# Reordering the second layer's attention steps and moving the differential-head normalisation into the attention tail

A Trainium2 kernel in raw Bass, reviewed for correctness before it was run.

## The reference

~~~python
import math
import jax, jax.numpy as jnp
from jax import lax
import numpy as np
D_MODEL = 1024
BATCH = 1
SEQ = 256
DEPTH = 2
DEC_BATCH = 1
DEC_SEQ = 32
PAST_LEN = 256
CHUNK = 64
Q_BLOCK = 128
N_A_LAYERS = DEPTH // 2
N_B_LAYERS = DEPTH - N_A_LAYERS
MLA_HEADS = 12
QK_NOPE_DIM = 64
QK_ROPE_DIM = 32
V_HEAD_DIM = 64
Q_LORA = 384
KV_LORA = 256
ROPE_BASE = 10000.0
DIFF_HEADS = 6
DIFF_DIM = 64
MEM_LEN = 256
MEM_HEADS = 4
MEM_DIM = 64
MEM_WIDTH = MEM_HEADS * MEM_DIM
MAIN_WIDTH = MLA_HEADS * V_HEAD_DIM
MIX_WIDTH = MAIN_WIDTH + MEM_WIDTH
A_IN = Q_LORA + KV_LORA + QK_ROPE_DIM + MEM_WIDTH
B_Q = DIFF_HEADS * 2 * DIFF_DIM
B_IN = B_Q + MEM_WIDTH
B_V = DIFF_HEADS * 2 * DIFF_DIM
NUM_BUCKETS = 32
MAX_DISTANCE = 128
N_EXPERTS = 16
N_GROUPS = 4
EXPERTS_PER_GROUP = N_EXPERTS // N_GROUPS
TOP_K = 2
D_EXPERT = 512
DN_ALPHA = (2 * DEPTH) ** 0.25
DN_BETA = (8 * DEPTH) ** -0.25
EPS = 1e-6
kernel_name = 'yoco_mla_diffattn_grouped_moe_stream_step'
def layernorm(x, g, b):
    xf = x.astype(jnp.float32)
    mu = jnp.mean(xf, -1, keepdims=True)
    var = jnp.mean(jnp.square(xf - mu), -1, keepdims=True)
    return ((xf - mu) * lax.rsqrt(var + EPS) * g.astype(jnp.float32) + b.astype(jnp.float32)).astype(x.dtype)
def rmsnorm(x, g):
    xf = x.astype(jnp.float32)
    return (xf * lax.rsqrt(jnp.mean(jnp.square(xf), -1, keepdims=True) + EPS) * g.astype(jnp.float32)).astype(x.dtype)
def rope(x, pos):
    half = x.shape[-1] // 2
    inv_freq = jnp.power(ROPE_BASE, -jnp.arange(half, dtype=jnp.float32) / half)
    ang = pos.astype(jnp.float32)[:, None] * inv_freq
    ang = ang.reshape((1, pos.shape[0]) + (1,) * (x.ndim - 3) + (half,))
    cos, sin = jnp.cos(ang).astype(x.dtype), jnp.sin(ang).astype(x.dtype)
    x1, x2 = x[..., :half], x[..., half:]
    return jnp.concatenate([x1 * cos - x2 * sin, x1 * sin + x2 * cos], -1)
def chunk_mask(q_pos, k_pos):
    return (k_pos[None, :] // CHUNK) <= (q_pos[:, None] // CHUNK)
def masked_softmax(logits, mask):
    return jax.nn.softmax(jnp.where(mask, logits.astype(jnp.float32), -jnp.inf), axis=-1)
def rel_bucket(rel):
    half = NUM_BUCKETS // 2
    max_exact = half // 2
    n = jnp.abs(rel)
    large = max_exact + (jnp.log(jnp.maximum(n, max_exact).astype(jnp.float32) / max_exact)
                         / math.log(MAX_DISTANCE / max_exact) * (half - max_exact)).astype(jnp.int32)
    large = jnp.minimum(large, half - 1)
    return jnp.where(rel > 0, half, 0) + jnp.where(n < max_exact, n, large)
def sweep_queries(fn, qs, q_pos):
    n = q_pos.shape[0]
    if n <= Q_BLOCK or n % Q_BLOCK:
        return fn(qs, q_pos)
    nb = n // Q_BLOCK
    qs_b = tuple(jnp.swapaxes(q.reshape((q.shape[0], nb, Q_BLOCK) + q.shape[2:]), 0, 1) for q in qs)
    out = lax.map(lambda a: fn(a[0], a[1]), (qs_b, q_pos.reshape(nb, Q_BLOCK)))
    out = jnp.swapaxes(out, 0, 1)
    return out.reshape((out.shape[0], n) + out.shape[3:])
def mla_attention(c_q, c_kv, k_pe, q_pos, k_pos, q_norm_g, w_uq, w_ukv):
    b, s, _ = c_q.shape
    q = (rmsnorm(c_q, q_norm_g) @ w_uq).reshape(b, s, MLA_HEADS, QK_NOPE_DIM + QK_ROPE_DIM)
    q_nope, q_pe = q[..., :QK_NOPE_DIM], rope(q[..., QK_NOPE_DIM:], q_pos)
    kv = (c_kv @ w_ukv).reshape(b, c_kv.shape[1], MLA_HEADS, QK_NOPE_DIM + V_HEAD_DIM)
    k_nope, v = kv[..., :QK_NOPE_DIM], kv[..., QK_NOPE_DIM:]
    scale = (QK_NOPE_DIM + QK_ROPE_DIM) ** -0.5
    def block(qs, qp):
        qn, qr = qs
        logits = jnp.einsum('bqhd,bkhd->bhqk', qn, k_nope) + jnp.einsum('bqhr,bkr->bhqk', qr, k_pe)
        probs = masked_softmax(logits * scale, chunk_mask(qp, k_pos))
        return jnp.einsum('bhqk,bkhd->bqhd', probs.astype(v.dtype), v)
    o = sweep_queries(block, (q_nope, q_pe), q_pos)
    return o.reshape(b, s, MAIN_WIDTH)
def diff_attention(q, k, v, q_pos, k_pos, lq1, lk1, lq2, lk2, norm_g, rel_bias, layer):
    b, s = q.shape[:2]
    lam_init = 0.8 - 0.6 * math.exp(-0.3 * layer)
    lam = (jnp.exp(jnp.sum(lq1.astype(jnp.float32) * lk1.astype(jnp.float32)))
           - jnp.exp(jnp.sum(lq2.astype(jnp.float32) * lk2.astype(jnp.float32))) + lam_init)
    scale = DIFF_DIM ** -0.5
    def block(qs, qp):
        (qb,) = qs
        logits = jnp.einsum('bqhmd,bkhmd->bhmqk', qb, k).astype(jnp.float32) * scale
        bias = rel_bias[rel_bucket(k_pos[None, :] - qp[:, None])]
        logits = logits + jnp.transpose(bias, (2, 0, 1))[None, :, None].astype(jnp.float32)
        probs = masked_softmax(logits, chunk_mask(qp, k_pos))
        attn = probs[:, :, 0] - lam * probs[:, :, 1]
        return jnp.einsum('bhqk,bkhe->bqhe', attn.astype(v.dtype), v)
    o = sweep_queries(block, (q,), q_pos)
    o = rmsnorm(o, norm_g) * (1.0 - lam_init)
    return o.reshape(b, s, B_V)
def memory_attention(q, mem_k, mem_v):
    b, s, _ = q.shape
    q = q.reshape(b, s, MEM_HEADS, MEM_DIM)
    logits = jnp.einsum('bqhd,bmhd->bhqm', q, mem_k).astype(jnp.float32) * MEM_DIM ** -0.5
    probs = jax.nn.softmax(logits, axis=-1)
    return jnp.einsum('bhqm,bmhd->bqhd', probs.astype(mem_v.dtype), mem_v).reshape(b, s, MEM_WIDTH)
def grouped_moe(x, router_w, router_bias, w_gate, w_up, w_down):
    b, s, d = x.shape
    t = x.reshape(b * s, d)
    n_tok = t.shape[0]
    scores = jax.nn.sigmoid((t @ router_w).astype(jnp.float32))
    biased = (scores + router_bias.astype(jnp.float32)).reshape(n_tok, N_GROUPS, EXPERTS_PER_GROUP)
    group_score = jnp.sum(lax.top_k(biased, TOP_K)[0], -1)
    _, g_sel = lax.top_k(group_score, 1)
    g_idx = jnp.broadcast_to(g_sel[:, :, None], (n_tok, 1, EXPERTS_PER_GROUP))
    in_group = jnp.take_along_axis(biased, g_idx, axis=1)[:, 0]
    _, local = lax.top_k(in_group, TOP_K)
    e_idx = g_sel * EXPERTS_PER_GROUP + local
    w = jnp.take_along_axis(scores, e_idx, axis=1)
    w = w / jnp.sum(w, -1, keepdims=True)
    gate = jnp.sum(jax.nn.one_hot(e_idx, N_EXPERTS, dtype=jnp.float32) * w[..., None], axis=1).astype(x.dtype)
    y = jnp.zeros_like(t)
    for e in range(N_EXPERTS):
        h = jax.nn.silu(t @ w_gate[e]) * (t @ w_up[e])
        y = y + gate[:, e:e + 1] * (h @ w_down[e])
    return y.reshape(b, s, d)
def trunk(x, pos, k_pos, mem_k, mem_v, past, p):
    b, s, _ = x.shape
    new_ckv, new_kpe = [], []
    shared = None
    for l in range(DEPTH):
        if l < N_A_LAYERS:
            h = x @ p['w_in_a'][l]
            c_q, c_kv, k_r, q_m = jnp.split(h, [Q_LORA, Q_LORA + KV_LORA, Q_LORA + KV_LORA + QK_ROPE_DIM], axis=-1)
            c_kv = rmsnorm(c_kv, p['kv_norm_g'][l])
            k_pe = rope(k_r, pos)
            new_ckv.append(c_kv)
            new_kpe.append(k_pe)
            if past is not None:
                c_kv = jnp.concatenate([past['ckv'][l], c_kv], axis=1)
                k_pe = jnp.concatenate([past['kpe'][l], k_pe], axis=1)
            o_main = mla_attention(c_q, c_kv, k_pe, pos, k_pos, p['q_norm_g'][l], p['w_uq'][l], p['w_ukv'][l])
        else:
            j = l - N_A_LAYERS
            if shared is None:
                kv = x @ p['w_kv_shared']
                dk = kv[..., :B_Q].reshape(b, s, DIFF_HEADS, 2, DIFF_DIM)
                dv = kv[..., B_Q:].reshape(b, s, DIFF_HEADS, 2 * DIFF_DIM)
                new_dk, new_dv = dk, dv
                if past is not None:
                    dk = jnp.concatenate([past['dk'], dk], axis=1)
                    dv = jnp.concatenate([past['dv'], dv], axis=1)
                shared = (dk, dv)
            h = x @ p['w_in_b'][j]
            q_d = h[..., :B_Q].reshape(b, s, DIFF_HEADS, 2, DIFF_DIM)
            q_m = h[..., B_Q:]
            o_main = diff_attention(q_d, shared[0], shared[1], pos, k_pos,
                                    p['lambda_q1'][j], p['lambda_k1'][j], p['lambda_q2'][j], p['lambda_k2'][j],
                                    p['diff_norm_g'][j], p['rel_bias'], l)
        o_mem = memory_attention(q_m, mem_k[l], mem_v[l])
        mix = jnp.concatenate([o_main, o_mem], axis=-1) @ p['w_out'][l]
        x = layernorm(DN_ALPHA * x + mix, p['ln1_g'][l], p['ln1_b'][l])
        ffn = grouped_moe(x, p['router_w'], p['router_bias'],
                          p['expert_w_gate'][l], p['expert_w_up'][l], p['expert_w_down'][l])
        x = layernorm(DN_ALPHA * x + ffn, p['ln2_g'][l], p['ln2_b'][l])
    return x, jnp.stack(new_ckv), jnp.stack(new_kpe), new_dk, new_dv
def setup_inputs(seed: int = 0) -> dict:
    key = jax.random.key(seed)
    ks = iter(jax.random.split(key, 40))
    d = D_MODEL
    def nrm(shape, scale=1.0):
        return jax.random.normal(next(ks), shape, jnp.float32) * scale
    def gain(shape):
        return 1.0 + nrm(shape, 0.01)
    ukv_col_scale = jnp.concatenate([jnp.ones((QK_NOPE_DIM,), jnp.float32),
                                     jnp.full((V_HEAD_DIM,), DN_BETA, jnp.float32)])
    inputs = {}
    inputs['x_prompt'] = nrm((BATCH, SEQ, d))
    inputs['x_sample'] = nrm((DEC_BATCH, DEC_SEQ, d))
    inputs['cache_mla_ckv'] = nrm((N_A_LAYERS, DEC_BATCH, PAST_LEN, KV_LORA))
    inputs['cache_mla_kpe'] = nrm((N_A_LAYERS, DEC_BATCH, PAST_LEN, QK_ROPE_DIM))
    inputs['cache_diff_k'] = nrm((DEC_BATCH, PAST_LEN, DIFF_HEADS, 2, DIFF_DIM))
    inputs['cache_diff_v'] = nrm((DEC_BATCH, PAST_LEN, DIFF_HEADS, 2 * DIFF_DIM), DN_BETA)
    inputs['cache_mem_k'] = nrm((DEPTH, DEC_BATCH, MEM_LEN, MEM_HEADS, MEM_DIM))
    inputs['cache_mem_v'] = nrm((DEPTH, DEC_BATCH, MEM_LEN, MEM_HEADS, MEM_DIM), DN_BETA)
    inputs['mem_prompt'] = nrm((BATCH, MEM_LEN, d))
    inputs['w_in_a'] = nrm((N_A_LAYERS, d, A_IN), d ** -0.5)
    inputs['q_norm_g'] = gain((N_A_LAYERS, Q_LORA))
    inputs['kv_norm_g'] = gain((N_A_LAYERS, KV_LORA))
    inputs['w_uq'] = nrm((N_A_LAYERS, Q_LORA, MLA_HEADS * (QK_NOPE_DIM + QK_ROPE_DIM)), Q_LORA ** -0.5)
    inputs['w_ukv'] = (nrm((N_A_LAYERS, KV_LORA, MLA_HEADS, QK_NOPE_DIM + V_HEAD_DIM), KV_LORA ** -0.5)
                       * ukv_col_scale).reshape(N_A_LAYERS, KV_LORA, MLA_HEADS * (QK_NOPE_DIM + V_HEAD_DIM))
    inputs['w_in_b'] = nrm((N_B_LAYERS, d, B_IN), d ** -0.5)
    inputs['w_kv_shared'] = jnp.concatenate([nrm((d, B_Q), d ** -0.5), nrm((d, B_V), d ** -0.5 * DN_BETA)], axis=-1)
    inputs['lambda_q1'] = nrm((N_B_LAYERS, DIFF_DIM), 0.1)
    inputs['lambda_k1'] = nrm((N_B_LAYERS, DIFF_DIM), 0.1)
    inputs['lambda_q2'] = nrm((N_B_LAYERS, DIFF_DIM), 0.1)
    inputs['lambda_k2'] = nrm((N_B_LAYERS, DIFF_DIM), 0.1)
    inputs['diff_norm_g'] = gain((N_B_LAYERS, 2 * DIFF_DIM))
    inputs['rel_bias'] = nrm((NUM_BUCKETS, DIFF_HEADS), 0.5)
    inputs['w_mem_kv'] = jnp.concatenate([nrm((DEPTH, d, MEM_WIDTH), d ** -0.5),
                                          nrm((DEPTH, d, MEM_WIDTH), d ** -0.5 * DN_BETA)], axis=-1)
    inputs['w_out'] = nrm((DEPTH, MIX_WIDTH, d), MIX_WIDTH ** -0.5 * DN_BETA)
    inputs['ln1_g'] = gain((DEPTH, d))
    inputs['ln1_b'] = nrm((DEPTH, d), 0.01)
    inputs['ln2_g'] = gain((DEPTH, d))
    inputs['ln2_b'] = nrm((DEPTH, d), 0.01)
    inputs['router_w'] = nrm((d, N_EXPERTS), d ** -0.5)
    inputs['router_bias'] = nrm((N_EXPERTS,), 0.01)
    inputs['expert_w_gate'] = nrm((DEPTH, N_EXPERTS, d, D_EXPERT), d ** -0.5)
    inputs['expert_w_up'] = nrm((DEPTH, N_EXPERTS, d, D_EXPERT), d ** -0.5)
    inputs['expert_w_down'] = nrm((DEPTH, N_EXPERTS, D_EXPERT, d), D_EXPERT ** -0.5 * DN_BETA)
    return inputs
def reference(x_prompt, x_sample, cache_mla_ckv, cache_mla_kpe, cache_diff_k, cache_diff_v, cache_mem_k, cache_mem_v,
              mem_prompt, w_in_a, q_norm_g, kv_norm_g, w_uq, w_ukv, w_in_b, w_kv_shared,
              lambda_q1, lambda_k1, lambda_q2, lambda_k2, diff_norm_g, rel_bias, w_mem_kv, w_out,
              ln1_g, ln1_b, ln2_g, ln2_b, router_w, router_bias, expert_w_gate, expert_w_up, expert_w_down):
    p = dict(w_in_a=w_in_a, q_norm_g=q_norm_g, kv_norm_g=kv_norm_g, w_uq=w_uq, w_ukv=w_ukv, w_in_b=w_in_b,
             w_kv_shared=w_kv_shared, lambda_q1=lambda_q1, lambda_k1=lambda_k1, lambda_q2=lambda_q2,
             lambda_k2=lambda_k2, diff_norm_g=diff_norm_g, rel_bias=rel_bias, w_out=w_out,
             ln1_g=ln1_g, ln1_b=ln1_b, ln2_g=ln2_g, ln2_b=ln2_b, router_w=router_w, router_bias=router_bias,
             expert_w_gate=expert_w_gate, expert_w_up=expert_w_up, expert_w_down=expert_w_down)
    b_p, s_p, _ = x_prompt.shape
    mem_kv = jnp.einsum('bmd,ldf->lbmf', mem_prompt, w_mem_kv)
    mem_k_p = mem_kv[..., :MEM_WIDTH].reshape(DEPTH, b_p, MEM_LEN, MEM_HEADS, MEM_DIM)
    mem_v_p = mem_kv[..., MEM_WIDTH:].reshape(DEPTH, b_p, MEM_LEN, MEM_HEADS, MEM_DIM)
    pos_p = jnp.arange(s_p, dtype=jnp.int32)
    y_prompt, ckv_p, kpe_p, dk_p, dv_p = trunk(x_prompt, pos_p, pos_p, mem_k_p, mem_v_p, None, p)
    n_new = x_sample.shape[1]
    n_past = cache_mla_ckv.shape[2]
    pos_s = n_past + jnp.arange(n_new, dtype=jnp.int32)
    k_pos_s = jnp.arange(n_past + n_new, dtype=jnp.int32)
    past = dict(ckv=cache_mla_ckv, kpe=cache_mla_kpe, dk=cache_diff_k, dv=cache_diff_v)
    y_sample, ckv_s, kpe_s, dk_s, dv_s = trunk(x_sample, pos_s, k_pos_s, cache_mem_k, cache_mem_v, past, p)
    return (y_prompt, y_sample, ckv_p, kpe_p, dk_p, dv_p, mem_k_p, mem_v_p, ckv_s, kpe_s, dk_s, dv_s)
_drawn_inputs = setup_inputs
def setup_inputs(seed=0):
    import zlib
    import numpy as np
    out = dict(_drawn_inputs(seed))
    spreads = {}
    factors = {'q_norm_g': 8.0,
     'kv_norm_g': 3.029,
     'ln2_g': 3.093,
     'cache_diff_k': 8.0,
     'cache_diff_v': 8.0,
     'lambda_q1': 3.213,
     'lambda_k1': 4.796,
     'lambda_q2': 4.804,
     'lambda_k2': 4.822,
     'diff_norm_g': 59.441,
     'ln2_b': 4.492}
    for name, (base, spread) in spreads.items():
        noise = np.random.default_rng([zlib.crc32(name.encode()), seed]).standard_normal(out[name].shape)
        drawn = base * np.exp(spread * noise) if base else spread * noise
        out[name] = __import__('jax').numpy.asarray(drawn.astype(out[name].dtype))
    for name, factor in factors.items():
        out[name] = (out[name] * factor).astype(out[name].dtype)
    return out
~~~

## The kernel before

This version passed the check below.

Parts that the change does not touch are left out, as marked.

~~~python
import math
from contextlib import ExitStack
import numpy as np
import concourse.bass as bass
from concourse import mybir
F32 = mybir.dt.float32
I32 = mybir.dt.int32
BF16 = mybir.dt.bfloat16
U32 = mybir.dt.uint32
ALU = mybir.AluOpType
ACT = mybir.ActivationFunctionType
AX = mybir.AxisListType
D = 1024
SEQ, DEC, PAST, MEM = 256, 32, 256, 256
NT = SEQ + DEC
NK = SEQ + PAST + DEC
DEPTH = 2
CHUNK = 64
P = 128
KC = D // P
AH, NOPE, ROPE, VD = 12, 64, 32, 64
QKD = NOPE + ROPE
QL, KVL = 384, 256
BH, BD = 6, 64
BQ = BH * 2 * BD
MH, MD = 4, 64
MW = MH * MD
MAIN = AH * VD
KVQ = (KVL + ROPE) // 4
A_IN = QL + KVL + ROPE + MW
NE, NG, EPG, FE = 16, 4, 4, 512
CAP = 64
PASSES = -(-NT // CAP)
PACK = 2 * NT
XGW = PACK + CAP
ROWS = NE * CAP
PAIR = (False, True)
PAIR_ROW = ROWS - 2 * CAP
ALPHA = (2 * DEPTH) ** 0.25
EPS = 1e-6
MASKED = -1e30
LAM_INIT = 0.8 - 0.6 * math.exp(-0.3 * 1)
TOKS = [(0, P), (P, P), (2 * P, DEC)]
KEYS = [(0, P), (P, P), (2 * P, P), (3 * P, P), (4 * P, DEC)]
SAMPLE_KEY = SEQ
NSK = PAST + DEC
BIAS_D0 = SEQ + DEC - 1
BIAS_W = BIAS_D0 + P
BIAS_ROWS = P + 2
CONST = {}
# ... lines 51 to 55 left out
CONST_W = _at
# ... lines 57 to 86 left out
def encoder_step(nc, ins, outs):
    ctx = ExitStack()
    with ctx:
        def sem(name):
            return ctx.enter_context(nc.semaphore(name))
        ARENA = 53000
        arena = ctx.enter_context(nc.sbuf_tensor("arena", [P, ARENA], F32))
# ... lines 94 to 106 left out
        SLOT = 4096
# ... lines 108 to 128 left out
        flag = ctx.enter_context(nc.sbuf_tensor("flag", [1, 1], I32))
        starts = ctx.enter_context(nc.sbuf_tensor("starts", [1, PASSES * NE], I32))
        out_row = ctx.enter_context(nc.sbuf_tensor("out_row", [P, 2 * 3], U32))
        sort_row = ctx.enter_context(nc.sbuf_tensor("sort_row", [P, 2 * 3], U32))
# ... lines 133 to 136 left out
        Z = base.at
# ... lines 138 to 233 left out
        bank = [ctx.enter_context(nc.psum_tensor(f"bank{i}", [P, 512], F32)) for i in range(8)]
        bias_dram = nc.dram_tensor("bias_rows", (BH, BIAS_ROWS, BIAS_W), F32, kind="Internal").ap()
        x_dram = nc.dram_tensor("sorted_rows", (PACK, D), F32, kind="Internal").ap()
        y_dram = nc.dram_tensor("expert_rows", (PASSES * ROWS, D), F32, kind="Internal").ap()
# ... lines 238 to 276 left out
        OV = ("ov_w", "ov_xg", "ov_gu", "ov_sig", "ov_h", "ov_ht", "ov_htc", "ov_y", "ov_yc", "ov_st", "ov_dve")
        ov = [{n: sem(f"{n}_{l}") for n in OV} for l in range(DEPTH)]
        out_mem = sem("out_mem"); out_kv = sem("out_kv"); out_dk = sem("out_dk"); out_y = sem("out_y")
        RING0, RING = 5, 3
        diff_jobs = [n + str(h) for h in range(BH) for n in ("qd", "kt")]
        diff_jobs = diff_jobs[0:6] + ["qm0"] + diff_jobs[6:8] + ["kts"] + diff_jobs[8:] + ["qm1"]
        stages = [
            ("memx", "av" * 2), ("x0", "vavav"), ("bias", "v"), ("memkv", "av"), ("memt0", "av"),
            ("ckv", "aaa"), ("cq", "aaa"), ("qm", "aa"), ("cqss", "a"), ("ckvt", "vav"), ("kpet", "vv"),
            ("v0", "av" * 4 + "v"),
# ... lines 287 to 293 left out
        job0, order, job_bank = {}, "", []
        for name, who in stages:
            job0[name] = len(order)
            order += who
            for n in range(job0[name], len(order)):
                job_bank.append(6 + n % 2 if name in diff_jobs else RING0 if name == "kvs" else RING0 + n % RING)
        def emptied(n):
            return evac[order[n]], order[:n + 1].count(order[n])
        def ring_bank(n):
            return bank[job_bank[n]]
        def bank_free(n):
            m = max((i for i in range(n) if job_bank[i] == job_bank[n]), default=None)
            return None if m is None else emptied(m)
        def mine(name, who):
            a = job0[name]
            s = dict(stages)[name]
            return [(k, a + k) for k in range(len(s)) if s[k] == who]
        def job_end(name):
            return job0[name] + len(dict(stages)[name])
        steps = [[("mp", h) for h in range(MH)] + [("ms", 0)]
                 + [s for g in range(3) for s in [("ap", 4 * g + k) for k in range(4)] + [("as", g)]],
                 [("dp", 0), ("dp", 1), ("dp", 2), ("mp", 0), ("dp", 3), ("ds", 0), ("mp", 1), ("dp", 4), ("dp", 5), ("ds", 1),
                  ("ds", 2), ("mp", 2), ("mp", 3), ("ms", 0)]]
        beside = {0: ("qd0", "kt0"), 1: ("qd1", "kt1"), 2: ("qd2", "kt2"), 3: ("qm0",), 4: ("qd3", "kt3", "kts"),
                  6: ("qd4", "kt4"), 7: ("qd5", "kt5"), 9: ("qm1",)}
        SEGS = {"mp": [(0, 256), (256, 512)], "ap": [(0, 128), (128, 384)], "dp": [(0, 128), (128, 384)]}
        BLOCKS = {"mp": [(0, 0, 0), (0, 1, 128), (1, 0, 256), (1, 1, 384)],
                  "ap": [(0, 0, 0), (1, 0, 128), (1, 1, 256)], "dp": [(0, 0, 0), (1, 0, 128), (1, 1, 256)]}
        NS = [len(s) for s in steps]
        def s_bank(l, n, m=0):
            return bank[(0, 1, 4)[n % 3] if l == 0 else ((0, 1), (4, 5))[m][n % 2]]
        WARM = ([128] * 6, [0] * 6)
        T_LAG, O_LAG = 2, 3
        w_mem = [ring[i][:, :].rearrange("p (k f) -> p k f", k=KC) for i in (0, 2)]
        mem_in1 = ring[3][:, 0:2 * D].rearrange("p (t d) -> p t d", t=2)
        mem_feat1 = ring[3][:, 2 * D:4 * D].rearrange("p (k m) -> p k m", k=KC)
        w_ina = [ring[2 + i][:, 0:4 * A_IN].rearrange("p (k f) -> p k f", k=4) for i in range(2)]
        w_uq = ring[4][:, 0:3 * AH * QKD].rearrange("p (k f) -> p k f", k=3)
        w_q = arena[:, 0:3 * AH * P].rearrange("p (k h f) -> p k h f", k=3, h=AH)
        w_ukv = ring[5][:, 0:2 * AH * 128].rearrange("p (k f) -> p k f", k=2)
        w_out = [ring[2 + i][:, :].rearrange("p (k f) -> p k f", k=4) for i in range(2)]
        w_kvs = [ring[i][:, :].rearrange("p (k f) -> p k f", k=KC) for i in (5, 2, 3)]
        w_inb = [ring[i][:, :].rearrange("p (k f) -> p k f", k=4) for i in (0, 1)]
        gu = [arena[:, 2 * j * SLOT:2 * (j + 1) * SLOT].rearrange("p (u k f) -> p u k f", u=2, k=KC) for j in range(2)]
        ups = [gu[0], gu_one, gu[1]]
        dn = [v.rearrange("p (h c n) -> p h c n", h=2, c=2) for v in (ring[4][:, :], ring[5][:, :], dn_one)]
# ... lines 340 to 362 left out
        ROW_BLOCKS = [(P * b, min(P, PACK - P * b)) for b in range(-(-PACK // P))]
        turns = [(b, k0) for b in range(len(ROW_BLOCKS)) for k0 in (0, 4)]
        TURNS = len(turns)
# ... lines 366 to 375 left out
        class Own:
            def __init__(self, eng, own):
                self.eng, self.own, self.n, self.last = eng, own, {}, None
            def __call__(self, ins, s=None):
# ... lines 380 to 382 left out
                self.last = (s, self.n[s.name])
            def settle(self):
                self.eng.wait_ge(*self.last)
        @block.sync
        def _(sp):
# ... lines 388 to 407 left out
            sp.dma_start(g_kv, ins["kv_norm_g"][0].partition_broadcast(P)).then_inc(small_in, 16)
            sp.dma_start(g_diff, ins["diff_norm_g"][0].partition_broadcast(P)).then_inc(small_in, 16)
            for i, name in enumerate(("lambda_q1", "lambda_k1", "lambda_q2", "lambda_k2")):
                sp.dma_start(lam_rows[:, i, :], ins[name][0].partition_broadcast(P)).then_inc(lam_in, 16)
# ... lines 412 to 428 left out
            def load_down(l, e, j, s):
                src = ins["expert_w_down"][l].rearrange("e (h p c) n -> e p h c n", h=2, c=2)
                for h in range(2):
                    sp.dma_start(dn[j][:, h], src[bass.ds(e, 1), :, h].rearrange("o p c n -> (o p) c n")).then_inc(s, 16)
            def experts(l, before_gu0, before_down, before_gu1):
                sp.wait_ge(proj_ready, job_end(before_gu0))
# ... lines 435 to 440 left out
                if l == 0:
                    load_down(0, 1, 1, dn_in[1])
                sp.wait_ge(o_ready, sum(NS[:l + 1]))
                load_up(l, 1, ups[1], up_in[1])
                if l == 1:
# ... lines 446 to 494 left out
            flat = bias_dram.rearrange("h r w -> h (r w)")
            def skewed(first_query, heads, rows, cols):
                a = BIAS_D0 - first_query
                v = flat[heads, a:a + P * (BIAS_W - 1)].rearrange("h (q w) -> q h w", w=BIAS_W - 1)
                return v[0:rows, :, 0:cols]
            sp.dma_start(bias_p[:, :, 0:P], skewed(0, slice(0, BH), P, P)).then_inc(bias_p_in, 16)
            sp.dma_start(bias_p[:, :, P:3 * P], skewed(P, slice(0, BH), P, 2 * P)).then_inc(bias_p_in, 16)
            for j in range(4):
                sp.dma_start(bias_s[32 * j:32 * j + 32], skewed(SEQ, slice(j // 2, BH, 2), DEC, NSK)).then_inc(bias_p_in, 16)
            half_loads("out1", ins["w_out"][1], "kvs")
            for n in (job0["kvs1"] + 1, job0["kvs1"] + 2, job0["kvs"]):
# ... lines 506 to 533 left out
        def _(pe):
# ... lines 535 to 561 left out
            def attention(l):
                s0 = sum(NS[:l])
                def scores(n):
# ... lines 565 to 567 left out
                    if l == 1 and n >= 2:
                        pe.wait_ge(stats_ready if steps[1][n - 2][0] in ("dp", "ds") else exp_done, s0 + n - 1)
                    b = s_bank(l, n)
                    if kind in ("mp", "ms"):
# ... lines 572 to 904 left out
            b = fill("bias")
            mm(b[0:BH, 0:BIAS_W], rel_tab[0:32, :], onehot[0:32, :], start=True, stop=True).then_inc(proj_ready, 1)
            pe.wait_ge(w_in["mem0"], 16)
            for n in range(2):
# ... lines 909 to 1043 left out
        def _(ac):
# ... lines 1045 to 1099 left out
            def attention(l):
                s0 = sum(NS[:l])
                def exps(n):
# ... lines 1103 to 1108 left out
                    if kind in ("mp", "ap"):
                        for i, (a, z) in enumerate(SEGS[kind]):
                            last = f(p[:, a:z], b[:, a:z], ACT.Exp, bias=neg_max[:, n % 3, i:i + 1],
                                     accum_out=row_sum[:, n % 3, i:i + 1])
                            if i == 0:
                                own(last)
                    elif kind == "dp":
                        for m in range(2):
                            for i, (a, z) in enumerate(SEGS[kind]):
                                c = 2 * i + m
                                last = f(prob1[:, n % 3, m, a:z], prob1[:, n % 3, m, a:z], ACT.Exp,
                                         bias=neg_max[:, n % 3, c:c + 1], accum_out=row_sum[:, n % 3, c:c + 1])
                                if (m, i) != (1, 1):
                                    own(last)
                    else:
                        nk = MEM if kind == "ms" else NSK
                        src = p[:, 0:nk] if kind == "ds" else b[:, 0:nk]
                        last = f(p[:, 0:nk], src, ACT.Exp, bias=neg_max[:, n % 3, 0:1],
                                 accum_out=row_sum[:, n % 3, 0:1])
                    own(last, exp_done)
                def turned(n):
                    kind, h = steps[l][n]
                    ac.wait_ge(pt_ready, s0 + n + 1)
                    pt = (prob_t if l == 0 else prob1_t)[:, n % 2, :]
                    w = {"mp": 512, "ap": 384, "dp": 384}.get(kind, 2 * P)
                    last = nc.scalar.copy(pt[:, 0:w], bank[2][:, 0:w])
                    if kind in ("as", "ds"):
                        own(last)
                        last = nc.scalar.copy(pt[0:DEC, 2 * P:3 * P], bank[2][0:DEC, 2 * P:3 * P])
                    own(last, pt_copied)
                def squares(n):
                    kind, h = steps[l][n]
                    if kind == "dp":
                        ac.wait_ge(o_ready, s0 + n + 1)
                        for t in range(2):
                            own(nc.scalar.mul(mix[:, t, P * h:P * h + P], bank[3][:, P * t:P * t + P],
                                              row_inv[:, n % 3, 2 * t:2 * t + 1]), o_copied if t else None)
                    ac.wait_ge(o_copied, s0 + n + 1)
                    for rows, t, hd in ([(P, 0, h), (P, 1, h)] if kind == "dp" else [(DEC, 2, 2 * h), (DEC, 2, 2 * h + 1)]):
                        own.settle()
                        own(f(sq_tmp[0:rows, :], mix[0:rows, t, P * hd:P * hd + P], ACT.Square,
                              accum_out=head_ss[0:rows, t, hd:hd + 1]))
                def new_queries(n):
                    for name in beside.get(n, ()):
                        for k, b in jobs(name):
                            dst = qd_feat if name[1] == "d" else qm1_feat
                            out_of(nc.scalar.mul(dst[:, int(name[2]), :], b[:, 0:NT], BD ** -0.5))
                if l == 1:
                    new_queries(0)
                for n in range(NS[l] + O_LAG):
                    if l == 0 and n < NS[0] and n >= 5 and (n - 5) % 5 == 0:
                        keys_queries((n - 5) // 5)
                    if l == 1 and n < NS[l]:
                        exps(n)
                        new_queries(n + 1)
                    if 0 <= n - T_LAG < NS[l]:
                        turned(n - T_LAG)
                    if l == 0 and n < NS[l]:
                        exps(n)
                    if n >= O_LAG and steps[l][n - O_LAG][0] in ("dp", "ds"):
                        squares(n - O_LAG)
            def keys_queries(g):
                for k, b in jobs(f"kq{g}"):
                    own(nc.scalar.copy(k_feat[0:NOPE, g % 2, k, 0:NK // 2], b[0:NOPE, 0:NK // 2]))
                    out_of(nc.scalar.copy(k_feat[0:NOPE, g % 2, k + 1, 0:NK // 2], b[NOPE:P, 0:NK // 2]))
            def root(n, t):
                ac.wait_ge(var_ready, ln_at(n, t))
                own(f(rstd[:, t, :], mean_var[:, t, 1:2], ACT.Sqrt, bias=eps_col, scale=1.0), var_root)
            def new_kv(t):
                for c, b in jobs(f"kvs{t}"):
                    moves = kvs_moves(t, c, b)
                    if c:
                        ac.wait_ge(ln_done, 6)
                    for d, s in moves[:-1]:
                        own(nc.scalar.copy(d, s))
                    out_of(nc.scalar.copy(*moves[-1]))
            def act_expert(j):
                return f(act[:, j, :], bank[j][:, 0:256], ACT.Exp, scale=-1.0)
            def fill_xg(j, at):
                at = ac.value_load(starts[0:1, at], min_val=0, max_val=PACK)
                return nc.scalar.copy(xg[:, j], xs[:, bass.ds(at, CAP), :].rearrange("p s k -> p k s"))
            def experts(l):
                def take(e):
# ... lines 1192 to 1238 left out
                with ac.If(more > 0):
# ... lines 1240 to 1242 left out
                    with ac.Fori(0, NE) as e:
                        with ac.Fori(0, PASSES - 1) as q:
                            n = (PASSES - 1) * e + q
                            fill_xg(0, bass.ds(NE * q + NE + e, 1)).then_inc(o["ov_xg"], 1)
                            ac.wait_ge(o["ov_gu"], n + 1)
                            act_expert(0).then_inc(o["ov_sig"], 1)
# ... lines 1249 to 1251 left out
                            for c in range(2):
                                ac.dma_start(y_dram[bass.ds(CAP * e + ROWS * q + ROWS, CAP), 512 * c:512 * c + 512],
                                             y_out[64 * c:64 * c + 64, 0, :]).then_inc(o["ov_st"], 16)
                            ac.wait_ge(o["ov_st"], 32 * n + 32)
            def after_attention(l):
# ... lines 1257 to 1265 left out
                ac.wait_ge(logits_ready, l + 1)
                own(f(r_exp[:, 0:2 * NE], bank[0][:, 0:2 * NE], ACT.Exp, scale=-1.0))
                own(f(r_exp[0:DEC, 2 * NE:3 * NE], bank[0][0:DEC, 2 * NE:3 * NE], ACT.Exp, scale=-1.0), logits_taken)
                experts(l)
                if l == 0:
                    copies("memx1", mem_dst(mem_feat1))
                memkv1 = jobs("memkv1")
                for t in range(3):
                    if l == 0 and t == 1:
                        copies("x2a", feat_dst)
                    root(2 * l + 1, t)
                    if l == 0 and t < 2:
                        k, b = next(memkv1)
                        own(nc.scalar.copy(mem_raw1[:, 0, k, :], b[:, 0:MW]))
                        out_of(nc.scalar.copy(mem_v1[:, k, :], b[:, MW:2 * MW]))
            attention(0)
            after_attention(0)
            new_kv(0)
            copies("x2b", lambda k, b: feat_dst(k + 2, b))
            new_kv(1)
            for k, b in jobs("memt1"):
                out_of(nc.scalar.copy(mem_kt1[:, k].rearrange("p c m -> p (c m)"), b[:, :]))
            copies("x2c", lambda k, b: feat_dst(k + 4, b))
            ac.wait_ge(out_mem, 64)
            ac.wait_ge(ss_ready, 1)
            attention(1)
            own.settle()
            own(f(head_ss[:, :, :], head_ss[:, :, :], ACT.Sqrt, bias=eps_col, scale=1.0 / (2 * BD)), ss_root)
            after_attention(1)
        @block.vector
        def _(ve):
            own = Own(ve, dve_own)
            V = nc.vector
            tt, ts, stt, red = V.tensor_tensor, V.tensor_scalar, V.scalar_tensor_tensor, V.tensor_reduce
            def step(ins, s=None):
                own(ins, s)
                own.settle()
            def jobs(name):
                for k, n in mine(name, "v"):
                    ve.wait_ge(proj_ready, n + 1)
                    yield k, ring_bank(n)
            def out_of(ins):
                own(ins, evac["v"])
            def copies(name, dst):
                for k, b in jobs(name):
                    d, s = dst(k, b)
                    out_of(V.tensor_copy(d, s))
            def feat_dst(k, b):
                if k == 4:
# ... lines 1315 to 1324 left out
            copies("x0", feat_dst)
            copies("bias", lambda k, b: (bias_row[0:BH, :], b[0:BH, 0:BIAS_W]))
            copies("memkv", lambda k, b: (mem_k0[:, k, :], b[:, :]))
            ve.wait_ge(evac["a"], order[:job0["memkv"] + 1].count("a"))
            own.settle()
            own(V.tensor_copy(mem_v, mem_k0[:, :, MW:2 * MW]))
            copies("memt0", lambda k, b: (mem_kt[:, k].rearrange("p c m -> p (c m)"), b[:, :]))
# ... lines 1332 to 1337 left out
            ve.wait_ge(kv_root, 1)
            step(V.reciprocal(row_sum[:, 1, 0:3], row_sum[:, 1, 0:3]))
            for t in range(3):
                own(stt(ckv_new[:, t, 0:KVL], ckv_raw[:, t, 0:KVL], row_sum[:, 1, t:t + 1], g_kv, ALU.mult, ALU.mult))
            cos = cst("cost").rearrange("p (t f) -> p t f", t=3)
            sin = cst("sint").rearrange("p (t f) -> p t f", t=3)
# ... lines 1344 to 1385 left out
            def attention(l):
                s0 = sum(NS[:l])
                def stats(n):
                    kind, h = steps[l][n]
# ... lines 1390 to 1392 left out
                    if kind == "ap":
                        step(V.memset(b[0:CHUNK, :].rearrange("p (q k) -> p q k", q=2)[:, :, CHUNK:P], MASKED))
                    if kind in ("ap", "mp"):
                        for i, (a, z) in enumerate(SEGS[kind]):
                            own(red(nm[:, i:i + 1], b[:, a:z], AX.X, ALU.max, negate=True),
                                stats_ready if i else None)
                    elif kind == "dp":
                        ve.wait_ge(pt_ready, s0 + n - 2)
                        for m in range(2):
                            own(tt(prob1[:, n % 3, m, :], s_bank(l, n, m)[:, 0:384], bias_p[:, h, :], ALU.add))
                        own.settle()
                        for i, (a, z) in enumerate(SEGS[kind]):
                            own(red(nm[:, 2 * i:2 * i + 2], prob1[:, n % 3, :, a:z], AX.X, ALU.max, negate=True),
                                stats_ready if i else None)
                    elif kind == "ds":
                        ve.wait_ge(pt_ready, s0 + n - 2)
                        p = prob1[:, n % 3].rearrange("p a b -> p (a b)")[:, 0:NSK]
                        step(tt(p, b[:, 0:NSK], bias_s[:, h, :], ALU.add))
                        own(red(nm[:, 0:1], p, AX.X, ALU.max, negate=True), stats_ready)
                    else:
                        nk = MEM if kind == "ms" else NSK
                        own(red(nm[:, 0:1], b[:, 0:nk], AX.X, ALU.max, negate=True), stats_ready)
                def post(n):
                    kind, h = steps[l][n]
                    own.settle()
                    ve.wait_ge(exp_done, s0 + n + 1)
                    if n >= 3 and steps[l][n - 3][0] == "dp":
                        ve.wait_ge(o_copied, s0 + n - 2)
                    rs, ri = row_sum[:, n % 3, :], row_inv[:, n % 3, :]
                    if kind in ("mp", "ap"):
                        own(V.reciprocal(ri[:, 0:2], rs[:, 0:2]), probs_ready)
                        return
                    p = prob[:, n % 2, :] if l == 0 else prob1[:, n % 3].rearrange("p a b -> p (a b)")
                    if kind == "dp":
                        step(V.reciprocal(ri[:, 0:4], rs[:, 0:4]))
                        step(stt(ri[:, 1:4:2], ri[:, 1:4:2], lam_s[:, 5:6], rs[:, 0:4:2], ALU.mult, ALU.mult))
                        for i, (a, z) in enumerate(SEGS[kind]):
                            own(stt(prob1[:, n % 3, 0, a:z], prob1[:, n % 3, 1, a:z], ri[:, 2 * i + 1:2 * i + 2],
                                    prob1[:, n % 3, 0, a:z], ALU.mult, ALU.add), probs_ready if i else None)
                        return
                    nk = MEM if kind == "ms" else NSK
                    step(V.reciprocal(ri[:, 0:1], rs[:, 0:1]))
                    if kind == "ds":
                        step(tt(ri[:, 0:1], ri[:, 0:1], map_coef, ALU.mult))
                    own(ts(p[:, 0:nk], p[:, 0:nk], ri[:, 0:1], None, ALU.mult), probs_ready)
                def outputs(n):
                    kind, h = steps[l][n]
                    if kind == "dp":
                        return
                    ve.wait_ge(o_ready, s0 + n + 1)
                    b = bank[3]
                    if kind in ("mp", "ap"):
                        c = (MAIN if kind == "mp" else 0) + 64 * h
                        own(tt(mix[:, 0:2, c:c + 64], b[:, 0:P].rearrange("p (q d) -> p q d", q=2),
                               row_inv[:, n % 3, 0:2].unsqueeze(2).broadcast_to([P, 2, 64]), ALU.mult), o_copied)
                    elif kind == "ds":
                        for j in range(2):
                            own(V.tensor_copy(mix[0:DEC, 2, 256 * h + P * j:256 * h + P * (j + 1)],
                                              b[DEC * j:DEC * (j + 1), 0:P]), o_copied if j else None)
                    else:
                        c = MAIN if kind == "ms" else 256 * h
                        for j in range(4):
                            own(V.tensor_copy(mix[0:DEC, 2, c + 64 * j:c + 64 * (j + 1)], b[DEC * j:DEC * (j + 1), 0:64]),
                                o_copied if j == 3 else None)
                def new_keys(n):
                    for name in beside.get(n, ()):
                        for k, b in jobs(name):
                            if name == "kts":
                                out_of(V.tensor_copy(kd_feat[:, :, 512:NK],
                                                     b[:, 0:BH * DEC].rearrange("p (h n) -> p h n", n=DEC)))
                            else:
                                out_of(V.tensor_copy(kd_feat[:, int(name[2]), 0:512], b[:, :]))
                if l == 0:
                    ve.wait_ge(out_mem, 32)
                else:
                    new_keys(0)
                for n in range(NS[l] + O_LAG):
                    if l == 0 and n < NS[0] and n >= 5 and (n - 5) % 5 == 0:
                        if n == 5:
                            ve.wait_ge(kpe_spread, 1)
                            ve.wait_ge(bias_out, 16)
                        keys_queries((n - 5) // 5)
                    if n < NS[l]:
                        stats(n)
                    if 1 <= n <= NS[l]:
                        post(n - 1)
                    if l == 1:
                        new_keys(n + 1)
                    if n >= O_LAG:
                        outputs(n - O_LAG)
            def new_kv(t):
                for c, b in jobs(f"kvs{t}"):
                    moves = kvs_moves(t, c, b)
                    for d, s in moves[:-1]:
                        own(V.tensor_copy(d, s))
                    out_of(V.tensor_copy(*moves[-1]))
            def ln_half(t, c):
                own(V.bn_stats(bn[:, t, 6 * c:6 * c + 6], x_tok[:, t, 512 * c:512 * c + 512]))
            def ln_stats(n, t):
                own.settle()
                step(V.bn_aggr(mean_var[:, t, :], bn[:, t, :]), var_ready)
                x = x_tok[:, t, :]
                ve.wait_ge(ln_in, 32 * (n + 1))
                own(stt(x, x, mean_var[:, t, 0:1], (ln1_par, ln2_par)[n % 2][:, 0, :], ALU.subtract, ALU.mult))
            def ln_finish(n, t):
                ve.wait_ge(var_root, ln_at(n, t))
                step(V.reciprocal(rstd[:, t, :], rstd[:, t, :]))
                x = x_tok[:, t, :]
                own(stt(x, x, rstd[:, t, :], (ln1_par, ln2_par)[n % 2][:, 1, :], ALU.mult, ALU.add), ln_done)
            def route(l):
                for_rows = lambda v: v.rearrange("p (g e) -> p g e", e=EPG)
                ve.wait_ge(logits_taken, l + 1)
                step(ts(score, r_exp, 1.0, None, ALU.add))
                step(V.reciprocal(score, score))
                step(tt(biased.rearrange("p (t e) -> p t e", e=NE), score.rearrange("p (t e) -> p t e", e=NE),
                        router_b.unsqueeze(1).broadcast_to([P, 3, NE]), ALU.add))
# ... lines 1509 to 1518 left out
                ranks(biased, 12, gt, eq, rank)
                step(stt(best, rank, 2.0, biased, ALU.is_lt, ALU.mult))
                step(red(gsum, for_rows(best), AX.X, ALU.add))
                ranks(gsum, 3, ggt, geq, gsel)
                step(ts(gsel, gsel, 0.5, None, ALU.is_lt))
                for s in range(2):
                    own(stt(for_rows(sel[:, s, :]), for_rows(rank), float(s), gsel.unsqueeze(2).broadcast_to([P, 12, 4]),
                            ALU.is_equal, ALU.mult))
                own.settle()
                step(tt(sel_any, sel[:, 0, :], sel[:, 1, :], ALU.add), sel_ready)
                def chosen(src, out):
# ... lines 1530 to 1532 left out
                step(tt(w_sum, w_ab[:, 0, :], w_ab[:, 1, :], ALU.add))
                step(V.reciprocal(w_sum, w_sum))
                for s in range(2):
                    own(tt(gates[:, s, :], w_ab[:, s, :], w_sum, ALU.mult))
# ... lines 1537 to 1569 left out
            def hidden(j, s, n, signal):
                ts(act[:, j, :], act[:, j, :], 1.0, None, ALU.add).then_inc(s, 1)
                ve.wait_ge(s, n + 1)
                V.reciprocal(act[:, j, :], act[:, j, :]).then_inc(s, 1)
                ve.wait_ge(s, n + 2)
                tt(act[:, j, :], act[:, j, :], bank[j][:, 0:256], ALU.mult).then_inc(s, 1)
# ... lines 1576 to 1637 left out
            def after_attention(l):
# ... lines 1639 to 1665 left out
                def combine(t):
                    n = TOKS[t][1]
                    if PAIR[l]:
                        ve.wait_ge(tile_ready, 3 * pairs(l) + t + 1)
                        sums = [sum_bank(t, c)[0:n, :] for c in range(2)]
                        for c in range(2):
                            own(V.bn_stats(bn[0:n, t, 6 * c:6 * c + 6], sums[c]))
                        own.settle()
                        step(V.bn_aggr(mean_var[0:n, t, :], bn[0:n, t, :]), var_ready)
                        ve.wait_ge(ln_in, 32 * (2 * l + 2))
                        for c in range(2):
                            own(stt(x_tok[0:n, t, 512 * c:512 * c + 512], sums[c], mean_var[0:n, t, 0:1],
                                    ln2_par[0:n, 0, 512 * c:512 * c + 512], ALU.subtract, ALU.mult))
                        return
                    ve.wait_ge(back_in[t], 32 * (l + 1))
                    for s in range(2):
                        step(stt(x_tok[0:n, t, :], back[0:n, s, t, :], gates[0:n, s, t:t + 1], x_tok[0:n, t, :],
                                 ALU.mult, ALU.add))
                    ln_half(t, 0)
                    ln_half(t, 1)
                    ln_stats(2 * l + 1, t)
                if PAIR[l]:
                    for t in range(3):
                        n = TOKS[t][1]
                        ve.wait_ge(back_in[t], 32 * (l + 1))
                        for s in range(2):
                            step(stt(x_tok[0:n, t, :], back[0:n, s, t, :], pair_gate[0:n, s, t:t + 1], x_tok[0:n, t, :],
                                     ALU.mult, ALU.add), part_ready if s else None)
                combine(0)
# ... lines 1695 to 1702 left out
            for t in range(3):
                step(V.memset(bn[:, t, 0:1], 0.0), mix_ready)
            after_attention(0)
            new_kv(0)
            copies("x2b", lambda k, b: feat_dst(k + 2, b))
            new_kv(1)
            for k, b in jobs("memt1"):
                out_of(V.tensor_copy(mem_kt1[:, k].rearrange("p c m -> p (c m)"), b[:, :]))
            for k, b in jobs("kvs"):
                for c in range(3):
                    for j in range(4):
                        at = 4 * P * c + P * j
                        dst = k_new[0:DEC, 2, at:at + P] if at < BQ else v_all[0:DEC, 4, at - BQ:at - BQ + P]
                        own(V.tensor_copy(dst, b[DEC * j:DEC * (j + 1), P * c:P * (c + 1)]),
                            evac["v"] if (c, j) == (2, 3) else None)
            ve.wait_ge(bias_p_in, 96)
            for c in (CHUNK, 384 - CHUNK):
                step(V.memset(bias_p[0:CHUNK, :, c:c + CHUNK], MASKED))
            own(V.memset(mix[:, 2, 0:MAIN], 0.0))
            step(V.memset(head_ss, 1.0), ss_ready)
            attention(1)
            ve.wait_ge(ss_root, 1)
            step(V.reciprocal(head_ss, head_ss))
            step(ts(head_ss, head_ss, 1.0 - LAM_INIT, None, ALU.mult))
            for t in range(3):
                for h in range(BH):
                    m = mix[:, t, P * h:P * h + P]
                    own(stt(m, m, head_ss[:, t, h:h + 1], g_diff, ALU.mult, ALU.mult), mix_ready if h == BH - 1 else None)
            after_attention(1)
        @block.gpsimd
        def _(po):
            own = Own(po, pool_own)
            G = nc.gpsimd
            own(G.memset(x_tok[:, 2, :], 0.0), x_cleared)
            own(G.memset(eps_col, EPS), raw_cleared)
            own(G.memset(ckv_raw[:, 2, :], 0.0), raw_cleared)
            for c, w, name in ((0, KVL, "ckv"), (KVL, ROPE, "kpe")):
                po.dma_start(ckv_past[:, :, c:c + w],
                             ins["cache_mla_" + name][0, 0].rearrange("(t p) f -> p t f", p=P)).then_inc(cache_in, 16)
            po.wait_ge(*emptied(job0["bias"]))
            po.dma_start(bias_dram, bias_row[0:BH, :].unsqueeze(1).broadcast_to([BH, BIAS_ROWS, BIAS_W])).then_inc(bias_out, 16)
            po.wait_ge(w_in["uq"], 16)
            po.wait_ge(proj_ready, job_end("memkv"))
            heads = w_uq.rearrange("p k (h f) -> p k h f", h=AH)
            half = ROPE // 2
            for dst, src in ((slice(0, QKD), slice(0, QKD)), (slice(QKD, QKD + half), slice(NOPE + half, QKD)),
                             (slice(QKD + half, P), slice(NOPE, NOPE + half))):
                own(G.tensor_copy(w_q[:, :, :, dst], heads[:, :, :, src]), wq_ready)
            own.settle()
            po.wait_ge(*emptied(job0["kpet"] + 1))
            for g in range(2):
# ... lines 1754 to 1760 left out
            def layer(l):
                po.wait_ge(o_ready, sum(NS[:l + 1]))
                ln_load(ln1_par, "ln1_g", "ln1_b", l)
                po.wait_ge(ln_done, 6 * l + 3)
# ... lines 1765 to 1797 left out
_INS = ["x_prompt", "x_sample", "cache_mla_ckv", "cache_mla_kpe", "cache_diff_k", "cache_diff_v", "cache_mem_k",
# ... lines 1799 to 1801 left out
_OUTS = [("y_prompt", (1, SEQ, D)), ("y_sample", (1, DEC, D)),
# ... lines 1803 to 1807 left out
def kernel(**inputs):
# ... lines 1809 to 1815 left out
    ins = {name[3:]: nc.dram_tensor(name, a.shape, mybir.dt.from_np(a.dtype), kind="ExternalInput").ap()
           for name, a in arrays.items()}
    outs = {name: nc.dram_tensor(f"out_{name}", shape, F32, kind="ExternalOutput").ap() for name, shape in _OUTS}
# ... lines 1819 to 1822 left out
~~~

## The change

The second layer's step list now runs all differential steps (`dp`, `ds`) first and leaves three prompt-memory steps (`mp`) and the sample-memory step (`ms`) for the end. The per-head sums of squares are therefore complete before attention drains. The scalar engine takes their square root right after the last exponential, and the vector engine scales the heads of `mix` in three portions during the three drain trips, so this work overlaps the last transposes and output matmuls. The projections for heads 4 and 5 move one step earlier to match, and `mix_ready` still rises once per token tile.

~~~diff
--- before.py
+++ after.py
@@ -311,12 +311,12 @@
         def job_end(name):
             return job0[name] + len(dict(stages)[name])
         steps = [[("mp", h) for h in range(MH)] + [("ms", 0)]
                  + [s for g in range(3) for s in [("ap", 4 * g + k) for k in range(4)] + [("as", g)]],
-                 [("dp", 0), ("dp", 1), ("dp", 2), ("mp", 0), ("dp", 3), ("ds", 0), ("mp", 1), ("dp", 4), ("dp", 5), ("ds", 1),
-                  ("ds", 2), ("mp", 2), ("mp", 3), ("ms", 0)]]
+                 [("dp", 0), ("dp", 1), ("dp", 2), ("mp", 0), ("dp", 3), ("ds", 0), ("dp", 4), ("dp", 5), ("ds", 1), ("ds", 2),
+                  ("mp", 1), ("mp", 2), ("mp", 3), ("ms", 0)]]
         beside = {0: ("qd0", "kt0"), 1: ("qd1", "kt1"), 2: ("qd2", "kt2"), 3: ("qm0",), 4: ("qd3", "kt3", "kts"),
-                  6: ("qd4", "kt4"), 7: ("qd5", "kt5"), 9: ("qm1",)}
+                  5: ("qd4", "kt4"), 6: ("qd5", "kt5"), 9: ("qm1",)}
         SEGS = {"mp": [(0, 256), (256, 512)], "ap": [(0, 128), (128, 384)], "dp": [(0, 128), (128, 384)]}
         BLOCKS = {"mp": [(0, 0, 0), (0, 1, 128), (1, 0, 256), (1, 1, 384)],
                   "ap": [(0, 0, 0), (1, 0, 128), (1, 1, 256)], "dp": [(0, 0, 0), (1, 0, 128), (1, 1, 256)]}
         NS = [len(s) for s in steps]
@@ -1160,8 +1160,11 @@
                         keys_queries((n - 5) // 5)
                     if l == 1 and n < NS[l]:
                         exps(n)
                         new_queries(n + 1)
+                    if l == 1 and n == NS[l] - 1:
+                        own.settle()
+                        own(f(head_ss[:, :, :], head_ss[:, :, :], ACT.Sqrt, bias=eps_col, scale=1.0 / (2 * BD)), ss_root)
                     if 0 <= n - T_LAG < NS[l]:
                         turned(n - T_LAG)
                     if l == 0 and n < NS[l]:
                         exps(n)
@@ -1288,10 +1291,8 @@
             copies("x2c", lambda k, b: feat_dst(k + 4, b))
             ac.wait_ge(out_mem, 64)
             ac.wait_ge(ss_ready, 1)
             attention(1)
-            own.settle()
-            own(f(head_ss[:, :, :], head_ss[:, :, :], ACT.Sqrt, bias=eps_col, scale=1.0 / (2 * BD)), ss_root)
             after_attention(1)
         @block.vector
         def _(ve):
             own = Own(ve, dve_own)
@@ -1434,8 +1435,18 @@
                     step(V.reciprocal(ri[:, 0:1], rs[:, 0:1]))
                     if kind == "ds":
                         step(tt(ri[:, 0:1], ri[:, 0:1], map_coef, ALU.mult))
                     own(ts(p[:, 0:nk], p[:, 0:nk], ri[:, 0:1], None, ALU.mult), probs_ready)
+                def head_norms(n):
+                    if n == 0:
+                        ve.wait_ge(ss_root, 1)
+                        step(V.reciprocal(head_ss, head_ss))
+                        step(ts(head_ss, head_ss, 1.0 - LAM_INIT, None, ALU.mult))
+                    for t, heads, whole in (((0, range(5), False),), ((0, (5,), True), (1, range(6), True), (2, range(5), False)),
+                                            ((2, (5,), True),))[n]:
+                        for h in heads:
+                            m = mix[:, t, P * h:P * h + P]
+                            own(stt(m, m, head_ss[:, t, h:h + 1], g_diff, ALU.mult, ALU.mult), mix_ready if whole and h == 5 else None)
                 def outputs(n):
                     kind, h = steps[l][n]
                     if kind == "dp":
                         return
@@ -1479,8 +1490,10 @@
                     if l == 1:
                         new_keys(n + 1)
                     if n >= O_LAG:
                         outputs(n - O_LAG)
+                    if l == 1 and n >= NS[l]:
+                        head_norms(n - NS[l])
             def new_kv(t):
                 for c, b in jobs(f"kvs{t}"):
                     moves = kvs_moves(t, c, b)
                     for d, s in moves[:-1]:
@@ -1720,15 +1733,8 @@
                 step(V.memset(bias_p[0:CHUNK, :, c:c + CHUNK], MASKED))
             own(V.memset(mix[:, 2, 0:MAIN], 0.0))
             step(V.memset(head_ss, 1.0), ss_ready)
             attention(1)
-            ve.wait_ge(ss_root, 1)
-            step(V.reciprocal(head_ss, head_ss))
-            step(ts(head_ss, head_ss, 1.0 - LAM_INIT, None, ALU.mult))
-            for t in range(3):
-                for h in range(BH):
-                    m = mix[:, t, P * h:P * h + P]
-                    own(stt(m, m, head_ss[:, t, h:h + 1], g_diff, ALU.mult, ALU.mult), mix_ready if h == BH - 1 else None)
             after_attention(1)
         @block.gpsimd
         def _(po):
             own = Own(po, pool_own)
~~~

## The check

The check is the build for the chip, then a run in the instruction-level simulator with its race detector on. The run must end, and the outputs must be finite and agree with the reference within bounds. The ways it can end:

A. it passes
B. a data race: two accesses to the same memory (SBUF, PSUM or DRAM) that nothing orders, a PSUM bank conflict among them
C. a semaphore race: a wait that different increments can meet, or an increment or clear that is not ordered with a wait and can change what the wait sees
D. deadlock or hang: instructions wait on each other for ever, whether the build finds the cycle, the simulator stops, or the run times out
E. NaN or inf turns up in an output or on the way
F. wrong values: finite, but they differ from the reference by more than the check allows
G. a read of memory that was never written or still holds another tile's data, or an access out of bounds
H. the build refuses the kernel: no space, an operand or instruction that the hardware rules do not allow, or a check of the builder such as low-precision accumulation
I. the chip stops the program with an error

## The review, before the run

New order for layer 1: 0 dp0, 1 dp1, 2 dp2, 3 mp0, 4 dp3, 5 ds0, 6 dp4, 7 dp5, 8 ds1, 9 ds2, 10 mp1, 11 mp2, 12 mp3, 13 ms0. NS[1] is still 14, so totals for `o_ready`, `exp_done`, `pt_ready` and `o_copied` do not move.

**Checked and found safe**
- Projections: `beside` 5 and 6 feed dp4 at 6 and dp5 at 7. The job order in `diff_jobs` is unchanged. qd4 reuses kt3's bank, kt4 that of kts, and both are emptied in vector trip 3.
- `head_ss`: the last squaring step is 9, issued in scalar trip 12. The square root comes in trip 13 behind `own.settle()`. The last signal there is `exp_done`, which only the scalar engine raises, so that wait is exact.
- Deadlock: `ve.wait_ge(ss_root, 1)` sits in vector trip 14. The root needs `stats_ready` of step 13 (vector trip 13), and earlier scalar work needs nothing later than that.
- `mix_ready`: still three increments in order 0, 1, 2. Tiles 0 and 1 follow `outputs(12)`, and tile 2 follows `outputs(13)`.
- `prob1`, three slots: dp and ds wait `pt_ready, s0 + n - 2`. For mp and ms, the scalar engine has already passed `turned(n-3)`.
- Score banks: the wait in `scores` selects by the kind of step n-2, so it follows the new order.
- Numerics: the same operations on the same operands.

**`row_inv`, three slots: the doubtful place**
`post(n)` writes `row_inv[:, n % 3]`. For an mp step, `outputs(n)` reads that slot on the vector engine two trips later. For dp the reader is the scalar engine, guarded by `ve.wait_ge(o_copied, s0 + n - 2)`. For mp the only guard in `post` is the `own.settle()` that opens it.

Steps 10 and 13 share slot 1. Step 10 was ds2, whose `outputs` never reads `row_inv`. It is now mp1, whose `outputs(10)` reads `row_inv[:, n % 3, 0:2]` at the end of trip 13. Trip 14 has no `stats`, so `post(13)` follows directly and writes `ri[:, 0:1]` in the same slot with `V.reciprocal`.

The settle between them waits on `self.last`, which is `o_copied` with the vector engine's own count. That count is 20 from layer 0 plus steps 3, 5, 8, 9 and 10, giving 25. The scalar engine also raises `o_copied` for the six dp steps, so ten finished steps already put it at 30. The settle passes without waiting for `outputs(10)`, whose completion would be value 31.

The next wait, `exp_done` for step 13, depends on scores and statistics, not on `outputs(10)`. Nothing orders the read before the overwrite except the order of the vector queue.

Layer 0 has the same pattern, ap at 16 and as at 19. There only the vector engine raises `o_copied`, so the settle is exact. The only other mp read in layer 1 whose slot is written again is followed by a `stats` whose signal makes the settle strong: mp0 at 3 shares slot 0 with dp4 at 6, and `stats(7)` lies between. The before version never had this reader at this position.

The Trainium skill's Vector engine page says queue order does not make a same-engine read-after-write safe. This pair is a write after a read, so a detector could exempt it. The opening settle appears to have no other job than this guard, which suggests the detector counts such pairs.

**Second doubt**
`mix_ready` for tiles 0 and 1 no longer implies that `outputs(13)` has read `bank[3]`. If the tensor engine's work after attention writes bank 3 with nothing that orders it after `outputs(13)`, that is also a race. The ring banks are 5 to 7, so this is less likely.

Least trust: `post(13)` directly after `outputs(10)`, with a settle on a semaphore that two engines raise.

Chances: A 30%, B 58%, C 3%, D 3%, E 1%, F 3%, G 1%, H 1%, I 0%.
Forecast: B.

## The result

The version failed with a data race.

~~~text
RaceCondition: Single-core race (core 0)
WRITE(arena) without proper synchronization with prior op READ(arena) which is DVE instruction #497, but this WRITE is only synchronized with DVE instructions through #495.
Prior Instruction I-5882 : DVE TensorTensor wait:S[o_ready]>=31 out=[dt.float32@arena_set+32596:[[53000, 128], [1024, 2], [1, 64]]] in=[dt.float32@bank3_set:[[512, 128], [1, 128]], dt.float32@arena_set+31750:[[53000, 128], [1, 2], [0, 64]]] op=AluOpType.mult  update:S[o_copied]++1
Current Instruction I-5885 : DVE Reciprocal wait:S[exp_done]>=34 out=[dt.float32@arena_set+31750:[[53000, 128], [1, 1]]] in=[dt.float32@arena_set+31738:[[53000, 128], [1, 1]]]  update:S[dve_own]++1
~~~

## The repair

A later version passed the same check. Against the failing version:

~~~diff
--- before.py
+++ after.py
@@ -1411,19 +1411,19 @@
                         step(tt(p, b[:, 0:NSK], bias_s[:, h, :], ALU.add))
                         own(red(nm[:, 0:1], p, AX.X, ALU.max, negate=True), stats_ready)
                     else:
                         nk = MEM if kind == "ms" else NSK
                         own(red(nm[:, 0:1], b[:, 0:nk], AX.X, ALU.max, negate=True), stats_ready)
                 def post(n):
                     kind, h = steps[l][n]
                     own.settle()
                     ve.wait_ge(exp_done, s0 + n + 1)
-                    if n >= 3 and steps[l][n - 3][0] == "dp":
+                    if n >= 3 and l == 1:
                         ve.wait_ge(o_copied, s0 + n - 2)
                     rs, ri = row_sum[:, n % 3, :], row_inv[:, n % 3, :]
                     if kind in ("mp", "ap"):
                         own(V.reciprocal(ri[:, 0:2], rs[:, 0:2]), probs_ready)
                         return
                     p = prob[:, n % 2, :] if l == 0 else prob1[:, n % 3].rearrange("p a b -> p (a b)")
                     if kind == "dp":
                         step(V.reciprocal(ri[:, 0:4], rs[:, 0:4]))
                         step(stt(ri[:, 1:4:2], ri[:, 1:4:2], lam_s[:, 5:6], rs[:, 0:4:2], ALU.mult, ALU.mult))
~~~

## Why

The race is on one slot of `row_inv`, between the `outputs` call that reads it and the `post` call, three steps later, that writes it again.

**Placing the two instructions.** `steps[0]` has 4 + 1 + 3 × 5 = 20 entries, so `s0` is 20 in layer 1. The prior instruction waits `o_ready` >= 31, which is `s0 + n + 1` with n = 10. That makes it `outputs(10)`, which is mp1 in the new order and multiplies by `row_inv[:, n % 3, 0:2]`. The current instruction waits `exp_done` >= 34, so n = 13. That makes it `post(13)`, the `V.reciprocal(ri[:, 0:1], rs[:, 0:1])` of the `ms` step. Both 10 % 3 and 13 % 3 are 1. Both instructions name arena offset 31750.

**What stood between them.** In vector trip 13 the order is `stats(13)`, `post(12)`, `outputs(10)`. That is one reduce, one reciprocal and one multiply, since neither `beside` nor `new_keys` adds anything there. Counting back from #497, the multiply, makes the reciprocal #496 and the reduce #495. The settle that opens `post(12)` waits for the reduce's `stats_ready`, which matches the tool's "only synchronized with DVE instructions through #495".

Trip 14 has no `stats`, so `post(13)` comes next. Its `own.settle()` waits on the last signal, `o_copied`, at the vector engine's own count. That count is 20 from layer 0 plus steps 3, 5, 8, 9 and 10, which is 25. The scalar engine raises the same semaphore once for each of the six `dp` steps. The total therefore reaches 25 after five layer-1 steps, while `outputs(10)` itself brings it to 31. The settle is already met and orders nothing. The exact wait, `ve.wait_ge(o_copied, s0 + n - 2)`, was skipped because it required step n - 3 to be `dp`.

**Why the earlier order passed.** There step 10 was ds2, whose output copies do not read `row_inv`. The `mp` steps that had a successor in their slot were 3 and 6. Their successors, `post(6)` and `post(9)`, come after `stats(7)` and `stats(10)`, so their settle waited on a later vector signal.

**The repair.** The changed condition `if n >= 3 and l == 1:` gives `post(13)` the wait `o_copied` >= 31. Before that point only 20 + 5 vector and 6 scalar increments exist, which is exactly 31. The wait cannot be met until `outputs(10)` has completed. This is a true ordering and does not merely silence the check.

Of the posts that gain the wait, 6, 8, 11, 12 and 13, only `post(13)` needed it. `post(6)` was already covered by `stats(7)`. Posts 8, 11 and 12 reuse slots of `ds` steps, whose output copies do not read `row_inv`. Layer 0 does not change: the old condition never held there, and only the vector engine raises `o_copied` in that layer.

The rest of the change (the early square root, the portioned `head_norms`, the moved projections) stands unaltered in the version that passed, so the bank 3 and `mix_ready` questions raised in the review did not trip the check.

**Not settled.** The body of `Own.__call__` is partly left out, so the value 25 is inferred from `self.last = (s, self.n[s.name])` and from the tool's statement about #495. The layout of `row_inv` is also left out. The offsets 31738 and 31750 fit `row_sum` and `row_inv`.

## On a chip

Nothing shown establishes harm on a chip: the pair is a read followed by a later write on one in-order engine. The Trainium skill's Vector engine page measures stale data for the opposite order, a read after a write with no semaphore, and gives no measurement for this one. The checker's objection is therefore certain, and a wrong result on silicon is unproven.

## The review in hindsight

The forecast was right, with the same two instructions and the same arithmetic. The deciding step was asking what value the opening settle of `post(13)` waits for, and noticing that `o_copied` is raised by two engines: 25 of the vector engine's own against 30 already reached without `outputs(10)`. The second deciding step was seeing that trip 14 has no `stats`, so no stronger signal falls between the read and the overwrite.

The 30% left on a pass rested on the idea that the detector might exempt a write after a read on one engine. The review itself noted that the opening settle has no other evident job. The explicit `o_copied` wait for `dp` is a cross-engine guard and does not decide that point, so the remaining doubt was reasonable. The second doubt, about bank 3, did not come true: the repaired version passes with that part unchanged.

## What to carry to other kernels

When one semaphore is raised by two engines, a wait at one engine's own count does not show that this engine's last instruction has finished if the other engine's increments can fill it. After reordering steps over rotating slots, list for each slot the last reader and the next writer again, and check that the guard's condition covers the new reader's kind. Look hardest at the drain trips, where the work that used to supply an ordering signal is missing. The detector in this run reported a write after a read on one engine, so do not count on queue order there.
